# A change to a kernel

A Trainium2 kernel in raw Bass. Each change is traced through the code before it is run; then its result is given, and at the end why.

## The inputs

From the reference program:

~~~python
D_MODEL = 1024
BATCH = 1
SEQ = 512
DEPTH = 1
CHUNK = 64
QUERY_BLOCK = 2 * CHUNK
SB_HEADS = 8
SB_HEAD_DIM = 64
SB_WIDTH = SB_HEADS * SB_HEAD_DIM
CONV_GROUPS = 8
CONV_WIDTH = D_MODEL // 2
CONV_K = 3
N_BRANCHES = 2
IN_WIDTH = 3 * SB_WIDTH + 3 * CONV_WIDTH + N_BRANCHES * D_MODEL
PEER_HEADS = 8
PEER_QUERY_DIM = 256
PEER_HALF = PEER_QUERY_DIM // 2
N_KEYS = 128
N_EXPERTS = N_KEYS * N_KEYS
PEER_TOPK = 16
PEER_TOKEN_BLOCK = 128
RMS_EPS = 1e-6
kernel_name = 'hybrid_stickbreak_shortconv_peer'
_drawn_inputs = setup_inputs
def setup_inputs(seed: int = 0) -> dict:
    key = jax.random.key(seed)
    ks = jax.random.split(key, 16)
    f32 = jnp.float32
    nrm = lambda k, shape, s: jax.random.normal(k, shape, f32) * s
    return {
        'x': nrm(ks[0], (BATCH, SEQ, D_MODEL), 1.0),
        'norm_mix': 1.0 + nrm(ks[1], (DEPTH, D_MODEL), 0.02),
        'w_in': nrm(ks[2], (DEPTH, D_MODEL, IN_WIDTH), D_MODEL ** -0.5),
        'conv_w': nrm(ks[3], (DEPTH, CONV_K, 1, CONV_WIDTH), CONV_K ** -0.5),
        'conv_b': nrm(ks[4], (DEPTH, CONV_WIDTH), 0.01),
        'w_branch_a': nrm(ks[5], (DEPTH, SB_WIDTH, D_MODEL), SB_WIDTH ** -0.5),
        'w_branch_b': nrm(ks[6], (DEPTH, CONV_WIDTH, D_MODEL), CONV_WIDTH ** -0.5),
        'w_out': nrm(ks[7], (DEPTH, D_MODEL, D_MODEL), D_MODEL ** -0.5),
        'norm_ffn': 1.0 + nrm(ks[8], (DEPTH, D_MODEL), 0.02),
        'w_q': nrm(ks[9], (DEPTH, D_MODEL, PEER_HEADS * PEER_QUERY_DIM), D_MODEL ** -0.5),
        'sub_keys': nrm(ks[10], (DEPTH, PEER_HEADS, 2, N_KEYS, PEER_HALF), PEER_HALF ** -0.5),
        'expert_u': nrm(ks[11], (DEPTH, N_EXPERTS, D_MODEL), D_MODEL ** -0.5),
        'expert_v': nrm(ks[12], (DEPTH, N_EXPERTS, D_MODEL), PEER_HEADS ** -0.5),
        'final_norm': 1.0 + nrm(ks[13], (D_MODEL,), 0.02),
    }
def setup_inputs(seed=0):
    import zlib
    import numpy as np
    out = dict(_drawn_inputs(seed))
    spreads = {}
    factors = {'conv_b': 4.98, 'final_norm': 7.535, 'norm_ffn': 2.675}
    for name, (base, spread) in spreads.items():
        noise = np.random.default_rng([zlib.crc32(name.encode()), seed]).standard_normal(out[name].shape)
        drawn = base * np.exp(spread * noise) if base else spread * noise
        out[name] = __import__('jax').numpy.asarray(drawn.astype(out[name].dtype))
    for name, factor in factors.items():
        out[name] = (out[name] * factor).astype(out[name].dtype)
    return out
~~~

## The kernel

This version passes the check below. Parts that the changes do not touch are left out, as marked.

~~~python
from contextlib import ExitStack
import numpy as np
import concourse.bass as bass
from concourse import mybir
F = mybir.dt.float32
R = mybir.dt.float32r
U32 = mybir.dt.uint32
ALU = mybir.AluOpType
ACT = mybir.ActivationFunctionType
X = mybir.AxisListType.X
ds = bass.ds
P = 128
T = 512
D = 1024
NB = T // P
C = D // P
SBW = 512
CW = 512
HEADS = 8
# ... lines 20 to 22 left out
KEYS = 128
LISTS = 16
TOPK = 16
# ... lines 26 to 29 left out
PRIMED = 1
# ... lines 31 to 38 left out
DT = DB * P
SPARSE = NB - 1
SLOTS = HEADS * TOPK
STEPS = KEYS
# ... lines 43 to 46 left out
    def put(self, name, kb, shape, dt=F):
        return self.nc.alloc_sbuf_tensor_at(name, shape, dt, offset=self.base + int(kb * KB))
def mix_program(nc, sem, psum, m, a, acc, sT, const, u_raw, u_in, u_view, ut_full, score, rank, gain, st):
# ... lines 50 to 92 left out
    S = {n: sem(n) for n in (
        "rows_in key_in sq_done var_ready root_ready xn_ready vec_T vec_in xT_full xT_hi xT_lo "
        "vT_full v_ready z_full z_copied abs_done soft_done sp_ready sp_hi sp_lo t_full "
        "t_used arg_ready att_ready av_full av_hi av_lo cv_y cv_hi cv_lo "
        "mg_sum mg_hi mg_lo oT_full x_added sum_consts xn_more scales "
        "key_T key_ready s_full s_out gain_in consts vchain vmax conv wcol made raw_b").split()}
# ... lines 99 to 111 left out
    def mix_sync(sp_):
# ... lines 113 to 127 left out
        sp_.dma_start(gain[:], a["norm_ffn"].broadcast_to([P, D])).then_inc(S["gain_in"], 16)
# ... lines 129 to 142 left out
        for i in range(3):
            sp_.dma_start(u_raw[i][:].unsqueeze(1), u_view[:, i:i + 1, :]).then_inc(u_in[i], 16)
    def mix_gpsimd(pool):
# ... lines 146 to 161 left out
        def split(slot, r):
            pool.wait_ge(w_hi[slot], r + 1)
            nc.gpsimd.tensor_tensor(wl[slot][:], raw[slot][:], wh[slot][:].bitcast(F),
                                    ALU.subtract).then_inc(w_lo[slot], 1)
# ... lines 166 to 174 left out
    def mix_tensor(pe):
        def chunk(out, slot, hi, lo, i, at, first, last):
            for n, (w, x) in enumerate(((wh, hi), (wh, lo), (wl, hi))):
                done = nc.tensor.matmul(out, w[slot][:, at, :], x[:, i, :],
# ... lines 179 to 194 left out
        def norm_project(first, r, parts):
            ring = len(nb_ring)
            for ready, more, blocks in parts[:-1]:
                pe.wait_ge(S["xn_ready"], ready)
# ... lines 199 to 204 left out
            for c in range(C):
# ... lines 206 to 208 left out
                if c == 0:
                    ready, more, blocks = parts[-1]
                    pe.wait_ge(S["xn_ready"], ready)
# ... lines 212 to 261 left out
        def pair(p, r, before=None):
# ... lines 263 to 281 left out
        def gated(r, before=None):
# ... lines 283 to 331 left out
        def score_list(slot, i):
            pe.wait_ge(taken[slot], i + (L4 + C // 2 + 1))
            pe.wait_ge(S["s_out"], i * 2 + PRIMED)
            at = slice(i * 2 + slot, i * 2 + slot + 1) if isinstance(i, int) else ds(i * 2 + slot, 1)
# ... lines 336 to 349 left out
        last.then_inc(ut_full[0], 1)
# ... lines 351 to 353 left out
    def mix_scalar(act):
# ... lines 355 to 369 left out
        def softplus_hi(p, e):
            act.wait_ge(S["sp_ready"], p * 2 + e + 1)
            nc.scalar.activation(sph[:, e, :], sp[:, e, :], ACT.Copy).then_inc(S["sp_hi"], 1)
# ... lines 373 to 375 left out
        def attention_hi(p):
            act.wait_ge(S["av_full"], p + 1)
            nc.scalar.activation(ath[:, ds(p, 1), :] if not isinstance(p, int) else ath[:, p:p + 1, :],
                                 av[:], ACT.Copy).then_inc(S["av_hi"], 1)
# ... lines 380 to 382 left out
        def high(slot, r):
            act.wait_ge(raw_in[slot], r * 16 + 16)
            act.wait_ge(tile_done[slot], r)
            nc.scalar.activation(wh[slot][:], raw[slot][:], ACT.Copy).then_inc(w_hi[slot], 1)
# ... lines 387 to 403 left out
        nc.scalar.activation(xn[:, NB - 1, 0:T], acc[:, NB - 1, 0:T], ACT.Copy, scale=rs[:, NB - 1:NB]).then_inc(S["xn_more"], 1)
# ... lines 405 to 408 left out
        def conv_hi(t):
            at = slice(t, t + 1) if isinstance(t, int) else ds(t, 1)
            act.wait_ge(S["cv_y"], t + 1)
            nc.scalar.activation(cvh[:, at, :], cy[:].unsqueeze(1), ACT.Copy).then_inc(S["cv_hi"], 1)
        def pair(p, r, before=None):
# ... lines 414 to 440 left out
        def gated(r, c, before=None):
# ... lines 442 to 456 left out
            at = slice(c, c + 1) if isinstance(c, int) else ds(c, 1)
            act.wait_ge(S["mg_sum"], c + 1)
            nc.scalar.activation(mgh[:, at, :], ga[:].unsqueeze(1), ACT.Copy).then_inc(S["mg_hi"], 1)
            act.wait_ge(S["mg_lo"], c + 1)
        gated(R0, 0, before=PAIRS - 1)
        with act.Fori(R0 + 1, L4) as r:
            gated(r, r - R0)
        def take_keys(g):
            act.wait_ge(S["key_T"], g + 1)
            nc.scalar.activation(keyT[:, 4 * g:4 * g + 4, :], zt[1 + g % 2][:], ACT.Copy).then_inc(S["key_ready"], 1)
# ... lines 467 to 487 left out
        for b in range(NB // 2, NB):
            nc.scalar.activation(xn[:, b, 0:T], acc[:, b, 0:T], ACT.Copy, scale=rs[:, b:b + 1]).then_inc(S["xn_more"], 1)
# ... lines 490 to 494 left out
        def copy_list(i, slot):
            act.wait_ge(S["s_full"], i * 2 + (slot + 1 + PRIMED))
            at = slice(i * 2 + slot, i * 2 + slot + 1) if isinstance(i, int) else ds(i * 2 + slot, 1)
            nc.scalar.activation(score[:, :, at, :], zt[slot][:].rearrange("p (b o k) -> p b o k", b=NB, o=1),
                                 ACT.Copy).then_inc(S["s_out"], 1)
# ... lines 500 to 520 left out
    def mix_vector(dve):
        done = [0]
        def chain(ins):
            done[0] += 1
            ins.then_inc(S["vchain"], 1)
            dve.wait_ge(S["vchain"], done[0])
        def scales(nth, blocks):
            va, r, t = (x[:, blocks] for x in (var, rs, tmp))
            nc.vector.tensor_scalar(va, ss[:, 0, blocks], 1.0 / D, EPS, ALU.mult, ALU.add).then_inc(S["var_ready"], 1)
# ... lines 530 to 534 left out
            nc.vector.tensor_tensor(r, r, t, ALU.mult).then_inc(S["scales"], 1)
            dve.wait_ge(S["scales"], nth)
        def scaled(b, columns):
            nc.vector.tensor_scalar(xn[:, b, columns], acc[:, b, columns], rs[:, b:b + 1], None,
                                    ALU.mult).then_inc(S["xn_ready"], 1)
        def squares(half, blocks, columns):
            for b in blocks:
                nc.vector.scalar_tensor_tensor(scrap[:, b, columns], acc[:, b, columns], 1.0, acc[:, b, columns], ALU.mult,
                                               ALU.mult, accum_out=ss[:, half, b:b + 1]).then_inc(S["sq_done"], 1)
        def norm_lo(first, gain):
            for c in range(C):
                dve.wait_ge(S["xT_hi"], first + c + 1)
                nc.vector.scalar_tensor_tensor(xl[:, c, :], nb_ring[c % 4][:], vecs[:, gain + c:gain + c + 1],
                                               xh[:, c, :].bitcast(F), ALU.mult,
                                               ALU.subtract).then_inc(S["xT_lo"], 1)
# ... lines 550 to 553 left out
        for g in range(2):
            dve.wait_ge(S["sq_done"], 2 * g + 2)
            scales(g + 1, slice(2 * g, 2 * g + 2))
            if g == 0:
                scaled(0, slice(0, D))
                scaled(1, slice(0, D))
            else:
                scaled(2, slice(0, T))
                scaled(2, slice(T, D))
                scaled(3, slice(T, D))
# ... lines 564 to 570 left out
        def wide(mask):
            return mask[:].unsqueeze(1).broadcast_to([P, 2, P])
        def magnitudes(p, e):
            dve.wait_ge(S["z_copied"], p * 2 + e + 1)
            nc.vector.scalar_tensor_tensor(sp[:, e, :], z[:, e, :], -1.0, z[:, e, :], ALU.mult,
                                           ALU.max).then_inc(S["abs_done"], 1)
        def soft(p, e):
# ... lines 578 to 581 left out
            for part in diagonals(sp, e):
                last = nc.vector.tensor_tensor(part, part, wide(causal), ALU.mult)
            last.then_inc(S["sp_ready"], 1)
        def soft_lo(p, e):
            dve.wait_ge(S["sp_hi"], p * 2 + e + 1)
            nc.vector.tensor_tensor(spl[:, e, :], sp[:, e, :], sph[:, e, :].bitcast(F), ALU.subtract).then_inc(S["sp_lo"], 1)
        def arguments(p):
            for e in range(2):
                dve.wait_ge(S["t_full"], p * 2 + e + 1)
                for b, n in enumerate((T, T, ZW - 2 * T)):
                    last = nc.vector.tensor_tensor(z[:, e, b * T:b * T + n], z[:, e, b * T:b * T + n],
                                                   zt[b][:, 0:n], ALU.subtract)
# ... lines 594 to 598 left out
        def attention_lo(p):
            dve.wait_ge(S["av_hi"], p + 1)
            at = slice(p, p + 1) if isinstance(p, int) else ds(p, 1)
            nc.vector.tensor_tensor(atl[:, at, :], av[:].unsqueeze(1), ath[:, at, :].bitcast(F),
                                    ALU.subtract).then_inc(S["av_lo"], 1)
        wcol = m.put("wcol", 198.5, [P, 4])
        def convolve(t):
# ... lines 606 to 609 left out
            at = slice(t, t + 1) if isinstance(t, int) else ds(t, 1)
            nc.vector.tensor_copy(wcol[:].unsqueeze(2), cols[:, :, at]).then_inc(S["wcol"], 1)
# ... lines 612 to 614 left out
            nc.vector.tensor_tensor(cz[:, 2:2 + T], pj[2][:], cc[:], ALU.mult).then_inc(taken[2], 1)
            dve.wait_ge(taken[2], t * 2 + 2)
            step(1, nc.vector.tensor_scalar(cy[:], cz[:, 2:2 + T], wcol[:, 2:3], wcol[:, 3:4], ALU.mult, ALU.add))
            step(2, nc.vector.scalar_tensor_tensor(cy[:], cz[:, 1:1 + T], wcol[:, 1:2], cy[:], ALU.mult, ALU.add))
            step(3, nc.vector.scalar_tensor_tensor(cy[:], cz[:, 0:T], wcol[:, 0:1], cy[:], ALU.mult, ALU.add))
            nc.vector.tensor_tensor(cy[:], cy[:], cb[:], ALU.mult).then_inc(S["cv_y"], 1)
            dve.wait_ge(S["cv_hi"], t + 1)
            nc.vector.tensor_tensor(cvl[:, at, :], cy[:].unsqueeze(1), cvh[:, at, :].bitcast(F),
                                    ALU.subtract).then_inc(S["cv_lo"], 1)
        def pair(p, before=None):
# ... lines 625 to 640 left out
        with dve.Fori(0, C) as c:
            dve.wait_ge(taken[1], c + (PAIRS + CT + 1))
            dve.wait_ge(tile_done[2], c + (PAIRS + CT + 1))
            nc.vector.tensor_tensor(gb[:], gb[:], zt[0][:], ALU.mult)
            nc.vector.tensor_tensor(ga[:], ga[:], pj[2][:], ALU.mult).then_inc(taken[2], 1)
# ... lines 646 to 648 left out
            nc.vector.tensor_tensor(mgl[:, ds(c, 1), :], ga[:].unsqueeze(1), mgh[:, ds(c, 1), :].bitcast(F),
                                    ALU.subtract).then_inc(S["mg_lo"], 1)
        def add_out(c):
            dve.wait_ge(S["oT_full"], c + 1 + PRIMED)
            part = acc[:, :, slice(c * P, c * P + P) if isinstance(c, int) else ds(c * P, P)]
# ... lines 654 to 658 left out
        squares(0, range(NB), slice(0, D - 2 * P))
# ... lines 660 to 662 left out
        squares(1, range(NB // 2), slice(D - 2 * P, D))
        dve.wait_ge(S["sq_done"], 3 * NB)
        chain(nc.vector.tensor_tensor(ss[:, 0, :], ss[:, 0, :], ss[:, 1, :], ALU.add))
        scales(3, slice(0, NB))
        for b in range(NB // 2):
            scaled(b, slice(0, T))
        for b in range(NB):
            scaled(b, slice(T, D))
        norm_lo(C, C)
        dve.wait_ge(S["gain_in"], 16)
        for h in range(HEADS - 1):
            dve.wait_ge(S["s_out"], h * 2 + 2 + PRIMED)
            for k in range(12 if h < HEADS - 2 else AHEAD):
# ... lines 676 to 678 left out
def rank_stage(nc, sem, m, score):
    left = m.put("left", 168, [P, 2, 2, KEYS])
    cand = m.put("cand", 170, [P, 2, TOPK, TOPK])
    cleft = m.put("cleft", 172, [P, 2, TOPK, TOPK])
    top = m.put("top", 174, [P, 2, 2, TOPK])
    pos = m.put("pos", 174.25, [P, 2, TOPK], U32)
    best = m.put("best", 175, [P, 2, HEADS, TOPK])
    picks = m.put("picks", 176, [P, 2, HEADS, 4, TOPK], U32)
    ranked = sem("ranked")
    EACH = 33
    best8, rest8 = slice(0, 8), slice(8, 16)
    flat_c, flat_l = (t[:].rearrange("p u x y -> p u (x y)") for t in (cand, cleft))
    def rank(dve, g, k):
        if g < HEADS:
            of = [(SPARSE, g, 0), (0, g, 1)]
            both_best, both_picks = best[:, :, g, :], picks[:, :, g, :, :]
        else:
            b, h = 1 + (g - HEADS) // PAIRS, 2 * ((g - HEADS) % PAIRS)
            of = [(b, h, b - 1), (b, h + 1, b - 1)]
            both_best, both_picks = best[:, b - 1, h:h + 2, :], picks[:, b - 1, h:h + 2, :, :]
        v, n0 = nc.vector, EACH * g
        parts = [(i, q, score[:, b, 2 * h + q, :], picks[:, s, h, 2 + q, :]) for i, (b, h, s) in enumerate(of) for q in range(2)]
        bests = [best[:, s, h, :] for b, h, s in of]
        if k == 0:
            for i, q, row, _ in parts:
                v.max(top[:, i, q, best8], row).then_inc(ranked, 1)
        elif k == 1:
            dve.wait_ge(ranked, n0 + 4)
            for i, q, row, place in parts:
                v.max_index(place[:, best8], top[:, i, q, best8], row).then_inc(ranked, 1)
        elif k == 2:
            for i, q, row, _ in parts:
                v.match_replace(left[:, i, q, :], top[:, i, q, best8], row, NEG).then_inc(ranked, 1)
        elif k == 3:
            dve.wait_ge(ranked, n0 + 12)
            for i, q, _, _ in parts:
                v.max(top[:, i, q, rest8], left[:, i, q, :]).then_inc(ranked, 1)
        elif k == 4:
            dve.wait_ge(ranked, n0 + 16)
            for i, q, _, place in parts:
                v.max_index(place[:, rest8], top[:, i, q, rest8], left[:, i, q, :]).then_inc(ranked, 1)
        elif k == 5:
            v.tensor_tensor(cand[:], top[:, :, 0, :].unsqueeze(3).broadcast_to([P, 2, TOPK, TOPK]),
                            top[:, :, 1, :].unsqueeze(2).broadcast_to([P, 2, TOPK, TOPK]), ALU.add).then_inc(ranked, 1)
        elif k == 6:
            dve.wait_ge(ranked, n0 + 21)
            for i in range(2):
                v.max(bests[i][:, best8], flat_c[:, i, :]).then_inc(ranked, 1)
        elif k == 7:
            dve.wait_ge(ranked, n0 + 23)
            for i in range(2):
                v.match_replace(flat_l[:, i, :], bests[i][:, best8], flat_c[:, i, :], NEG).then_inc(ranked, 1)
        elif k == 8:
            for i in range(2):
                v.max_index(pos[:, i, best8], bests[i][:, best8], flat_c[:, i, :]).then_inc(ranked, 1)
        elif k == 9:
            dve.wait_ge(ranked, n0 + 25)
            for i in range(2):
                v.max(bests[i][:, rest8], flat_l[:, i, :]).then_inc(ranked, 1)
        elif k == 10:
            dve.wait_ge(ranked, n0 + 29)
            for i in range(2):
                v.max_index(pos[:, i, rest8], bests[i][:, rest8], flat_l[:, i, :]).then_inc(ranked, 1)
        elif k == 11:
            dve.wait_ge(ranked, n0 + 31)
            v.tensor_single_scalar(both_picks[:, :, 0, :], pos[:], 4, ALU.logical_shift_right).then_inc(ranked, 1)
            v.tensor_single_scalar(both_picks[:, :, 1, :], pos[:], TOPK - 1, ALU.bitwise_and).then_inc(ranked, 1)
    return rank, ranked, EACH, best, picks
G4 = 4
ROUNDS = KEYS // G4 // 2
FIRST, EVERY = 12, 36
EACH_BLOCK = P // 8
BATCHES = DT // 8
def hot_step(k):
    return FIRST + EVERY * (k // EACH_BLOCK) + 2 * (k % EACH_BLOCK) + 2
HOT = {hot_step(k): k for k in range(BATCHES)}
# ... lines 755 to 761 stand in the diff
GATED_OUT = {8: SPARSE, 11: 0}
for _b in range(1, DB):
    _n0 = FIRST + EVERY * _b
    KEYED[_b] = (_n0 - 9, _n0 - 7, _n0 - 5, _n0 - 3)
    GATED_IN[_n0 - 10] = (_b,)
# ... lines 767 to 785 stand in the diff
        k = x % RING if x < SLOTS else (x - SLOTS) % RING_D
        before = users.setdefault(k, [])
        plan.append((k, before[-1] + 1 if before else 0, len(before) + 1))
        before.append(x)
    return plan
PLAN = ring_plan()
def experts_program(nc, sem, psum, m, a, acc, sT, const, score, rank_of, gain, st, hd, gd, raw, u_in, u_view, ut_full, shared, out):
    rank, ranked, EACH, best, picks = rank_of
    scores_out, last_tile, tiles = shared
    ident, iota = const["ident"], const["iota"]
    xh, xl = sT
    uh = [m.put(f"uh{i}", 84 + 4 * i, [P, C, P], R) for i in range(2)]
    ul = [m.put(f"ul{i}", 92 + 4 * i, [P, C, P], R) for i in range(2)]
    hb = [m.put(f"hb{i}", 108 + 1.5 * i, [P, DT]) for i in range(2)]
# ... lines 800 to 807 stand in the diff
    gate_lo = m.put("gate_lo", 184.5, [P, DT])
    x3 = m.put("x3", 16, [P, C, T])[:, :, DT:T]
    acc3 = acc[:, SPARSE, :].rearrange("p (c f) -> p c f", c=C)
    index = m.put("index", 111, [P, SLOTS], U32)
    weight = m.put("weight", 111.5, [P, SLOTS])
    dots = m.put("dots", 186, [P, SLOTS])
    gate3 = m.put("gate3", 186.5, [P, SLOTS])
    ring = [m.put(f"ring{i}", kb, [P, D]) for i, kb in enumerate((187.75, 191.75, 195.75, 199.75, 203.75, 104, 180))]
    v_raw = [m.put(f"v_raw{i}", 52 + 16 * i, [P, G4, D]) for i in range(2)]
    vh = [m.put(f"vh{i}", kb, [P, G4, D], R) for i, kb in enumerate((112, 84))]
    vl = [m.put(f"vl{i}", kb, [P, G4, D], R) for i, kb in enumerate((128, 16))]
    dh = [m.put(f"dh{i}", kb, [P, G4, DT]) for i, kb in enumerate((144, 168))]
    dg = [m.put(f"dg{i}", kb, [P, DT // 32, G4, 32]) for i, kb in enumerate((150, 174))]
    wh = [m.put(f"dwh{i}", kb, [P, G4, DT], R) for i, kb in enumerate((156, 32))]
    wl = [m.put(f"dwl{i}", kb, [P, G4, DT], R) for i, kb in enumerate((162, 38))]
    fnorm = m.put("fnorm", 100, [P, D])
    fst = m.put("fst", 44, [P, 4, NB])
    ss, var, rs, tmp = (fst[:, i, :] for i in range(4))
    utp = psum[:, 6 * T:8 * T], psum[:, 0:2 * T]
    zb = [psum[:, (5 - i) * T:(6 - i) * T] for i in range(2)]
    gp = psum[:, 2 * T:4 * T]
    sums = [psum[:, i * T:(i + 1) * T] for i in range(2 * DB)]
    ut_hi, ut_lo, u_mm, h_done, h_out, hot_ready, hot_hi, hot_lo, g_full = (
# ... lines 831 to 837 stand in the diff
    v_in, dg_in, dh_in, v_hi, v_lo, w_f, w_hi, w_lo, mm_done = (
        [sem(f"d_{n}{i}") for i in range(2)] for n in ("v_in", "g_in", "h_in", "v_hi", "v_lo", "w_f", "w_hi", "w_lo", "mm_done"))
    Z = {n: sem("d_" + n) for n in "fn_in sum_full sq root vchain normed out var added".split()}
    hv = hd.rearrange("i (r s) t -> i r s t", s=2)
    uv = u_view.rearrange("i (r s) d -> i r s d", s=4)
    vv = a["expert_v"][0].rearrange("(i r j) d -> i r (j d)", r=KEYS // G4, j=G4)
    hg = hd.rearrange("i (r j) t -> i r (j t)", j=G4)
    gv = gd.rearrange("b i (r x) -> i b r x", x=G4 * 32)
    HALF = STEPS // 2
    ORDER = {SPARSE: 0, 0: 1, 1: 2, 2: 3}
    def experts_sync(sp_):
        for free in (*ut_full, *u_mm, *h_done, *g_full, S["g_evac"], S["g_sum"], *v_lo, *w_lo):
            sp_.sem_inc(free, PRIMED)
        for free in (*h_out, S["g_out"]):
            sp_.sem_inc(free, PRIMED * 16)
        def load(r, buffers=range(4)):
            for s in buffers:
                sp_.wait_ge(ut_full[s % 2], r * 2 + s // 2)
                sp_.dma_start(raw[s][:].unsqueeze(1), uv[:, ds(r, 1), s, :]).then_inc(u_in[s], 16)
        def load_rows(s, at):
            sp_.dma_start(v_raw[s][:].rearrange("p j d -> p (j d)").unsqueeze(1), vv[:, at, :]).then_inc(v_in[s], 16)
        def load_part(s, j):
            sp_.dma_start(v_raw[s][:, j:j + 1, :], vv[:, s:s + 1, j * D:(j + 1) * D]).then_inc(v_part[s], 16)
        def send(q):
            sp_.wait_ge(S["g_sum"], 8 * q + 8 + PRIMED)
            sp_.dma_start(gd[:, :, :].rearrange("b p x -> p b x")[:, q:q + 1, :],
                          grid[:].rearrange("p j n -> p (j n)").unsqueeze(1)).then_inc(S["g_out"], 16)
        def load_acts(s, at):
            sp_.dma_start(dh[s][:].rearrange("p j t -> p (j t)").unsqueeze(1), hg[:, at, :]).then_inc(dh_in[s], 16)
        def load_gates(s, at):
            sp_.dma_start(dg[s][:].rearrange("p b j n -> p b (j n)"),
                          gv[:, :, at, :].rearrange("p b o x -> p b (o x)")).then_inc(dg_in[s], 16)
        sp_.wait_ge(last_tile, tiles)
        load(0, range(3, 4))
        for r in range(1, STEPS // 4):
            load(r, range(2))
# ... lines 874 to 890 stand in the diff
        with sp_.Fori(1, ROUNDS) as r:
            for s in range(2):
                sp_.wait_ge(w_lo[s], r + PRIMED)
                load_acts(s, ds(r * 2 + s, 1))
                load_gates(s, ds(r * 2 + s, 1))
                sp_.wait_ge(v_lo[s], r + PRIMED)
                load_rows(s, ds(r * 2 + s, 1))
        for n, b in enumerate((SPARSE, *range(DB))):
            sp_.wait_ge(Z["normed"], n + 1)
            sp_.dma_start(out[0, b * P:(b + 1) * P, :], acc[:, b, :]).then_inc(Z["out"], 16)
        sp_.wait_ge(Z["out"], NB * 16)
    def experts_tensor(pe):
        def transposes(n, q=0):
            s = n % 2
            pe.wait_ge(u_in[n % 4], q * 16 + (n // 4 * 16 + 16))
            pe.wait_ge(ut_lo[s], q * 2 + n // 2)
            for c in range(C):
                last = nc.tensor.transpose(utp[s][:, c * P:(c + 1) * P], raw[n % 4][:, c * P:(c + 1) * P], ident[:])
            last.then_inc(ut_full[s], 1)
        def products(n, q=0):
            s = n % 2
            pe.wait_ge(ut_lo[s], q * 2 + (n // 2 + 1))
            pe.wait_ge(h_done[s], q * 2 + (n // 2 + PRIMED))
            for c in range(C):
                for i, (w, x) in enumerate(((uh, xh), (uh, xl), (ul, xh))):
                    last = nc.tensor.matmul(zb[s][:, 0:DT], w[s][:, c, :], x[:, c, 0:DT],
# ... lines 917 to 921 left out
        def turn(b):
            pe.wait_ge(S["sel_ready"], b + 1)
            pe.wait_ge(S["g_evac"], b * (P // 4) + PRIMED)
            for n, bank in enumerate((gp[:, 0:P], gp[:, P:2 * P], gp[:, T:T + P])):
                last = nc.tensor.transpose(bank, sel[:, ORDER[b] % 2, n, :], ident[:])
            last.then_inc(S["selT_full"], 1)
        def spread(x, q=0):
            s, half = x // 2 % 2, x % 2
            if half == 0:
# ... lines 931 to 934 left out
            for n in range(4):
                at = 4 * half + n
                last = nc.tensor.matmul(gp[:, n * 2 * P:(n + 1) * 2 * P], hot[s][:, at, 0, :],
                                        hot[s][:, at, 1:3, :].rearrange("p g k -> p (g k)"), start=True, stop=True)
            last.then_inc(g_full[s], 1)
        with pe.Fori(0, FIRST // 4) as q:
            for n in range(4):
                step(n, q)
        for b in range(DB):
            n0 = FIRST + EVERY * b
# ... lines 945 to 952 left out
        for n in range(FIRST + EVERY * DB, STEPS - 1):
            step(n)
        products(STEPS - 1)
        def down(s, r, first=False, final=False):
            pe.wait_ge(v_lo[s], r + 1 + PRIMED)
            pe.wait_ge(w_lo[s], r + 1 + PRIMED)
            for k in range(2 * DB):
                b, half = k // 2, k % 2
                if first and k >= 4:
                    pe.wait_ge(h_done[5 - k], HALF + PRIMED)
                for j in range(G4):
                    for n, (w, v) in enumerate(((wh, vh), (wh, vl), (wl, vh))):
                        last = nc.tensor.matmul(sums[k], w[s][:, j, b * P:(b + 1) * P],
                                                v[s][:, j, half * T:(half + 1) * T],
                                                start=(first and j == 0 and n == 0),
                                                stop=(final and j == G4 - 1 and n == 2))
                if final:
                    last.then_inc(Z["sum_full"], 1)
# ... lines 971 to 975 left out
        with pe.Fori(1, ROUNDS - 1) as r:
            for s in range(2):
                down(s, r)
        down(0, ROUNDS - 1)
        down(1, ROUNDS - 1, final=True)
    def experts_scalar(act, last_list):
        def high(n):
            s, r = n % 2, n // 2
            act.wait_ge(ut_full[s], r + 1 + PRIMED)
            act.wait_ge(u_mm[s], r + PRIMED)
            nc.scalar.activation(uh[s][:].rearrange("p c f -> p (c f)"), utp[s], ACT.Copy).then_inc(ut_hi[s], 1)
        def gelu(n):
# ... lines 988 to 990 left out
            nc.scalar.activation(hb[s][:], zb[s][:, 0:DT], ACT.Gelu).then_inc(h_done[s], 1)
            act.wait_ge(h_done[s], r + 1 + PRIMED)
            act.dma_start(hv[:, r:r + 1, s, :], hb[s][:].unsqueeze(1)).then_inc(h_out[s], 16)
        def exps(*blocks):
            nc.scalar.preload_act_table_set("exp_and_others")
            for b in blocks:
                gates = sel[:, ORDER[b] % 2, 2, :]
                act.wait_ge(S["exp_in"], ORDER[b] + 1)
                nc.scalar.activation(gates, gates, ACT.Exp).then_inc(S["exp_out"], 1)
            nc.scalar.preload_act_table_set("gelu_and_others")
        def keep(b):
            act.wait_ge(S["selT_full"], b + 1)
            nc.scalar.activation(selT[:, :, b * P:(b + 1) * P], gp[:, 0:2 * P].rearrange("p (q t) -> p q t", q=2),
                                 ACT.Copy).then_inc(S["selT_in"], 1)
        def hi(k):
            s = k % 2
            act.wait_ge(S["hot_eq"], k + 1)
            for n in range(8):
                t = 8 * k + n
                last = nc.scalar.activation(hot[s][:, n, 1, :], hot[s][:, n, 2, :].bitcast(F), ACT.Copy,
                                            scale=gate_hi[:, t:t + 1].bitcast(F))
            last.then_inc(hot_hi[s], 1)
        def evac(x):
            k, half = x // 2, x % 2
            act.wait_ge(g_full[k % 2], k // 2 * 2 + half + 1 + PRIMED)
            if x >= 2:
                act.wait_ge(S["g_sum"], x - 1 + PRIMED)
            nc.scalar.activation(parts[half][:].rearrange("p n g k -> p (n g k)"), gp, ACT.Copy).then_inc(S["g_evac"], 1)
        def rows_hi(s, r):
            if isinstance(r, int) and r == 0:
                act.wait_ge(v_part[s], G4 * 16)
# ... lines 1022 to 1027 stand in the diff
        high(0)
        last_list()
        for n in range(STEPS):
            if n + 1 < STEPS:
                high(n + 1)
            if n in HOT:
                hi(HOT[n])
            gelu(n)
            if n in EXPS:
                exps(*EXPS[n])
            if n in SPREAD:
                evac(SPREAD[n])
            if n - FIRST in range(0, EVERY * DB, EVERY):
# ... lines 1041 to 1051 stand in the diff
            for s in range(2):
# ... lines 1053 to 1058 stand in the diff
            nc.scalar.activation(rs[:, b:b + 1], var[:, b:b + 1], ACT.Sqrt).then_inc(Z["root"], 1)
        nc.scalar.preload_act_table_set("sqrt_and_others")
        act.wait_ge(S["row_used"], 2 * SLOTS)
        norm(0, SPARSE)
        for b in range(DB):
            act.wait_ge(Z["added"], 2 * b + 2)
            norm(b + 1, b)
    def experts_gpsimd(pool):
        tables = a["expert_u"][0], a["expert_v"][0]
        def fetch(x):
            k, used, _ = PLAN[x]
            if used:
                pool.wait_ge(S["row_used"], used)
            if k == 5:
                pool.wait_ge(ut_full[1], HALF + PRIMED)
            nc.gpsimd.indirect_dma_start(
                out=ring[k][:], out_offset=None, in_=tables[x // SLOTS],
                in_offset=bass.IndirectOffsetOnAxis(ap=index[:, x % SLOTS:x % SLOTS + 1], axis=0),
            ).then_inc(row_in[k], 16)
        def lo(k):
# ... lines 1079 to 1081 left out
            nc.gpsimd.tensor_tensor(low_, low_.bitcast(F), gate_lo[:, 8 * k:8 * k + 8].unsqueeze(2).broadcast_to([P, 8, KEYS]),
                                    ALU.mult).then_inc(hot_lo[s], 1)
# ... lines 1084 to 1090 left out
        for n in range(STEPS):
            if n == 7:
                pool.wait_ge(S["index_ready"], 1)
                for x in range(RING):
                    fetch(x)
            elif n > 7:
# ... lines 1097 to 1100 left out
            if n in HOT:
                lo(HOT[n])
        for x in range(RING + rows_done(126), 2 * SLOTS):
            fetch(x)
    def experts_vector(dve):
        def low(n):
            s, r = n % 2, n // 2
            dve.wait_ge(ut_hi[s], r + 1)
            nc.vector.tensor_tensor(ul[s][:].rearrange("p c f -> p (c f)"), utp[s],
                                    uh[s][:].rearrange("p c f -> p (c f)").bitcast(F), ALU.subtract).then_inc(ut_lo[s], 1)
        def keys(b, p):
            half, q, nth = slice(p // 2 * 4, p // 2 * 4 + 4), p % 2, ORDER[b] * 4 + p
            of = picks[:, 0 if b == SPARSE or b == 1 else 1, half, :, :]
            view = eq[:].rearrange("p (h k) x -> p h k x", h=HEADS // 2)
            all_ = [P, HEADS // 2, TOPK, TOPK]
            if p == 0:
                dve.wait_ge(ranked, EACH * {SPARSE: 8, 0: 8, 1: 12, 2: 16}[b])
            if nth:
                dve.wait_ge(S["found"], nth)
            nc.vector.tensor_tensor(view, of[:, :, q, :].unsqueeze(3).broadcast_to(all_),
                                    iota[:, 0:TOPK].unsqueeze(1).unsqueeze(1).broadcast_to(all_),
                                    ALU.is_equal).then_inc(S["eq_hot"], 1)
            dve.wait_ge(S["eq_hot"], nth + 1)
            nc.vector.tensor_tensor(view, view, of[:, :, 2 + q, :].unsqueeze(2).broadcast_to(all_),
                                    ALU.mult).then_inc(S["eq_key"], 1)
            dve.wait_ge(S["eq_key"], nth + 1)
            nc.vector.tensor_reduce(sel[:, ORDER[b] % 2, q, p // 2 * 64:p // 2 * 64 + 64], eq[:], X,
                                    ALU.add).then_inc(S["found"], 1)
        def address():
            dve.wait_ge(S["found"], 4)
            nc.vector.scalar_tensor_tensor(index[:], sel[:, 0, 0, :], float(KEYS), sel[:, 0, 1, :], ALU.mult,
                                           ALU.add).then_inc(S["index_ready"], 1)
        def gate_in(b):
            gates = sel[:, ORDER[b] % 2, 2, :].rearrange("p (h k) -> p h k", h=HEADS)
            of = best[:, 0 if b == SPARSE or b == 1 else 1]
            nc.vector.tensor_tensor(gates, of, of[:, :, 0:1].broadcast_to([P, HEADS, TOPK]), ALU.subtract).then_inc(S["exp_in"], 1)
        def gate_out(b):
            n = ORDER[b]
            gates = sel[:, n % 2, 2, :].rearrange("p (h k) -> p h k", h=HEADS)
            dve.wait_ge(S["exp_out"], n + 1)
            nc.vector.tensor_reduce(total[:, 0, :], gates, X, ALU.add).then_inc(S["gate_norm"], 1)
            dve.wait_ge(S["gate_norm"], 2 * n + 1)
            nc.vector.reciprocal(total[:, 1, :], total[:, 0, :]).then_inc(S["gate_norm"], 1)
            dve.wait_ge(S["gate_norm"], 2 * n + 2)
            to = gate3[:].rearrange("p (h k) -> p h k", h=HEADS) if b == SPARSE else gates
            scaled = nc.vector.tensor_tensor(to, gates, total[:, 1, :].unsqueeze(2).broadcast_to([P, HEADS, TOPK]), ALU.mult)
            if b != SPARSE:
                dve.wait_ge(S["found"], 4 * n + 4)
                scaled.then_inc(S["sel_ready"], 1)
            else:
                scaled.then_inc(S["weighed"], 1)
        def split_gates(b):
            cols = slice(b * P, (b + 1) * P)
            dve.wait_ge(S["selT_full"], b + 1)
            nc.vector.tensor_copy(gate_hi[:, cols], gp[:, T:T + P]).then_inc(S["gate_split"], 1)
            dve.wait_ge(S["gate_split"], 2 * b + 1)
            nc.vector.tensor_tensor(gate_lo[:, cols], gp[:, T:T + P], gate_hi[:, cols].bitcast(F), ALU.subtract).then_inc(S["gate_split"], 1)
            dve.wait_ge(S["gate_split"], 2 * b + 2)
            dve.wait_ge(S["selT_in"], b + 1)
        def one_hots(k):
            s, cols = k % 2, slice(8 * k, 8 * k + 8)
            keys_ = iota[:].unsqueeze(1).broadcast_to([P, 8, KEYS])
            dve.wait_ge(g_full[s], k // 2 * 2 + PRIMED)
            nc.vector.tensor_tensor(hot[s][:, :, 2, :], selT[:, 1, cols].unsqueeze(2).broadcast_to([P, 8, KEYS]), keys_,
                                    ALU.is_equal).then_inc(S["hot_eq"], 1)
            nc.vector.tensor_tensor(hot[s][:, :, 0, :], selT[:, 0, cols].unsqueeze(2).broadcast_to([P, 8, KEYS]), keys_,
                                    ALU.is_equal).then_inc(hot_ready[s], 1)
        def row(x):
            slot, _, uses = PLAN[x]
            at = ring[slot][:].rearrange("p (c f) -> p c f", c=C)
            k = x % SLOTS
            dve.wait_ge(row_in[slot], uses * 16)
            if x < SLOTS:
                nc.vector.scalar_tensor_tensor(at, at, 1.0, x3, ALU.mult, ALU.mult,
                                               accum_out=dots[:, k:k + 1]).then_inc(S["row_used"], 1)
            else:
                if x > SLOTS:
                    dve.wait_ge(S["row_used"], x)
                nc.vector.scalar_tensor_tensor(acc3, at, weight[:, k:k + 1], acc3, ALU.mult, ALU.add).then_inc(S["row_used"], 1)
# ... lines 1180 to 1185 stand in the diff
        def weights(s, r):
            dve.wait_ge(dh_in[s], r * 16 + 16)
            dve.wait_ge(dg_in[s], r * 16 + 16)
            w = dh[s][:].rearrange("p j (b n) -> p j b n", n=32)
            nc.vector.tensor_tensor(w, w, dg[s][:].rearrange("p b j n -> p j b n"), ALU.mult).then_inc(w_f[s], 1)
        for n in range(STEPS):
            low(n)
            if n < 3:
                if n == 0:
                    dve.wait_ge(scores_out, LISTS + PRIMED)
                for k in range((AHEAD, 13, 19)[n], (13, 19, 24)[n]):
                    rank(dve, HEADS - 2 + k // 12, k % 12)
            elif n == 3:
                nc.vector.scalar_tensor_tensor(x3, acc3, st[:, 3, SPARSE:SPARSE + 1], gain[:].rearrange("p (c f) -> p c f", c=C),
                                               ALU.mult, ALU.mult).then_inc(S["x3_ready"], 1)
            for b in (1, 2):
                t = n - (FIRST + EVERY * b - 34)
                if 0 <= t < 24:
                    for i in range(2 * t - 2, 2 * t + 2) if t % 2 else ():
                        rank(dve, 4 + 4 * b + i // 12, i % 12)
            if n in KEY_STEP:
                keys(*KEY_STEP[n])
            for b in GATED_IN.get(n, ()):
                gate_in(b)
            if n == KEYED[SPARSE][3]:
                dve.wait_ge(S["x3_ready"], 1)
                address()
            if n in GATED_OUT:
                gate_out(GATED_OUT[n])
            if n - FIRST - 1 in range(0, EVERY * DB, EVERY):
                split_gates((n - FIRST - 1) // EVERY)
            if n in HOT:
                one_hots(HOT[n])
# ... lines 1219 to 1234 stand in the diff
                dve.wait_ge(S["weighed"], 2)
            for x in range(rows_done(127 + z - 1), rows_done(127 + z)):
                row(x)
        for x in range(rows_done(127 + 2 * ROUNDS - 1), 2 * SLOTS):
            row(x)
        done = [0]
        def chain(ins):
            done[0] += 1
            ins.then_inc(Z["vchain"], 1)
            dve.wait_ge(Z["vchain"], done[0])
        def norm_out(n, b):
            va, r, t = (x[:, b:b + 1] for x in (var, rs, tmp))
            dve.wait_ge(Z["sq"], n + 1)
            nc.vector.tensor_scalar(va, ss[:, b:b + 1], 1.0 / D, EPS, ALU.mult, ALU.add).then_inc(Z["var"], 1)
            dve.wait_ge(Z["root"], n + 1)
            chain(nc.vector.reciprocal(r, r))
            chain(nc.vector.tensor_tensor(t, r, r, ALU.mult))
            chain(nc.vector.tensor_tensor(t, t, va, ALU.mult))
            chain(nc.vector.tensor_scalar(t, t, -0.5, 1.5, ALU.mult, ALU.add))
            chain(nc.vector.tensor_tensor(r, r, t, ALU.mult))
            nc.vector.scalar_tensor_tensor(acc[:, b, :], acc[:, b, :], r, fnorm[:], ALU.mult,
                                           ALU.mult).then_inc(Z["normed"], 1)
        dve.wait_ge(Z["fn_in"], 16)
        norm_out(0, SPARSE)
        for k in range(2 * DB):
            if k % 2 == 0 and k:
                norm_out(k // 2, k // 2 - 1)
            b, half = k // 2, k % 2
            dve.wait_ge(Z["sum_full"], k + 1)
            part = acc[:, b, half * T:(half + 1) * T]
            nc.vector.tensor_tensor(part, part, sums[k], ALU.add).then_inc(Z["added"], 1)
# ... lines 1266 to 1268 left out
def layer(nc, a, out):
    ctx = ExitStack()
    with ctx:
        def sem(name):
            return ctx.enter_context(nc.semaphore(name))
        psum = ctx.enter_context(nc.psum_tensor("psum", [P, 8 * T], F))
        banks = [psum[:, i * T:(i + 1) * T] for i in range(8)]
        m = Map(nc, (nc.sbuf_base + 63) // 64 * 64)
        acc = m.put("acc", 0, [P, NB, D])
# ... lines 1278 to 1283 left out
        gain = m.put("gain", 203.75, [P, D])
        hd = nc.dram_tensor("expert_act", (P, KEYS, DT), F).ap()
        gd = nc.dram_tensor("expert_gate", (DT // 32, P, KEYS * 32), F).ap()
        u_raw = [m.put(f"u_raw{i}", kb, [P, D]) for i, kb in enumerate((100, 104, 136, 140))]
        u_in = [sem(f"u_in{i}") for i in range(4)]
        u_view = a["expert_u"][0].rearrange("(i j) d -> i j d", j=KEYS)
        ut_full = [sem(f"ut_full{i}") for i in range(2)]
        rank_of = rank_stage(nc, sem, m, score)
        mix, *shared = mix_program(nc, sem, banks, m, a, acc, sT, const, u_raw, u_in, u_view, ut_full, score, rank_of[0], gain, st)
        experts = experts_program(nc, sem, psum, m, a, acc, sT, const, score, rank_of, gain, st, hd, gd, u_raw, u_in, u_view,
                                  ut_full, shared, out)
# ... lines 1295 to 1315 left out
_INS = ["x", "norm_mix", "w_in", "conv_w", "conv_b", "w_branch_a", "w_branch_b", "w_out", "norm_ffn", "w_q",
        "sub_keys", "expert_u", "expert_v", "final_norm"]
def kernel(**inputs):
# ... lines 1319 to 1326 left out
    out = nc.dram_tensor("out_0", (1, T, D), F, kind="ExternalOutput").ap()
# ... lines 1328 to 1330 left out
~~~

## The check

Each version is built for the chip and then run in the instruction-level simulator with its race detector on. The run must end, and the outputs must be finite and agree with the reference within bounds. A version can fail by a data race, a semaphore race, a deadlock, NaN or inf, wrong values, a read of memory that it has not written, or a refusal by the build. The simulator fills memory that was never written with NaN and refuses most reads of bytes that still belong to an earlier tile. The race detector takes semaphore waits and drains, with what follows from them, as order. Queue order serves between TensorE's matmuls and transposes, except in the row-tile case below; on another engine it does not order a compute instruction's write after an earlier compute instruction's read, whatever the distance. It also counts as data races, when nothing orders them, two engines on one PSUM bank and 32-partition quadrant, reads included; two matmuls from different row tiles of one tiling mode into one bank and quadrant; and two Pool instructions in which different Q7 cores both read or both write the same 16 partitions, the cores being counted from each operand's start partition. A wait on an engine's compute instruction covers its earlier compute instructions. Most reads of SBUF or PSUM bytes last written under another tensor's name are refused, padding included.

## Change 1, to the kernel above

~~~diff
--- before.py
+++ after.py
@@ -755,7 +755,7 @@
 SPREAD = {hot_step(k) + 2 + h: 2 * k + h for k in range(BATCHES) for h in range(2)}
 GATHER = {hot_step(k) + 3 + h: 2 * k + h for k in range(BATCHES) for h in range(2)}
 SEND = {hot_step(4 * q + 3) + 4: q for q in range(BATCHES // 4)}
-V_EARLY = 22
+AHEAD_AT = (12, 13, 14, 15, 19, 20, 22, 23)
 KEYED = {SPARSE: (3, 4, 5, 6), 0: (7, 8, 9, 10)}
 GATED_IN = {4: (SPARSE, 0)}
 EXPS = {7: (SPARSE, 0)}
@@ -767,19 +767,23 @@
     EXPS[_n0 - 8] = (_b,)
     GATED_OUT[_n0 - 2] = _b
 KEY_STEP = {n: (b, p) for b, steps in KEYED.items() for p, n in enumerate(steps)}
+IN_UP = 120
 def rows_of(n):
     t = (n - FIRST - 2) % EVERY
-    if n < 11 or n in KEY_STEP:
+    if n < 11 or n in KEY_STEP or n > 125:
         return 0
-    if n in HOT or n in GATED_OUT or n in (FIRST + 1, FIRST + EVERY + 1):
+    if n in HOT or n in GATED_OUT or n == FIRST + 1 or n > 123:
         return 1
     if FIRST + 2 <= n < FIRST + 2 + EVERY + 24 and t < 24:
         return t % 4 // 3
-    return 2
+    if n > FIRST + EVERY * 2 and (n % 8 == 7 or n > 117 and n % 2):
+        return 1
+    return 3 if FIRST < n < FIRST + EVERY * 2 and t > 32 and t < 35 else 2
 def rows_done(n):
     if n < 128:
-        return min(SLOTS, sum(rows_of(i) for i in range(n + 1)))
-    return SLOTS + (n - 127) * SLOTS // (2 * ROUNDS)
+        return min(IN_UP, sum(rows_of(i) for i in range(n + 1)))
+    z = n - 127
+    return IN_UP + 4 * z if z <= 2 else SLOTS + (z - 2) * SLOTS // (2 * ROUNDS - 2)
 def ring_plan():
     plan, users = [], {}
     for x in range(2 * SLOTS):
@@ -800,8 +804,8 @@
     grid = m.put("grid", 112, [P, KEYS, 32])
     parts = [m.put(f"parts{i}", 128 + 4 * i, [P, 4, 2, KEYS]) for i in range(2)]
     hot = [m.put(f"hot{i}", 144 + 12 * i, [P, 8, 3, KEYS], R) for i in range(2)]
-    sel = m.put("sel", 52, [P, 2, 3, HEADS * TOPK])
-    total = m.put("total", 55, [P, 2, HEADS])
+    sel = m.put("sel", 80, [P, 2, 3, HEADS * TOPK])
+    total = m.put("total", 83, [P, 2, HEADS])
     eq = m.put("eq", 76, [P, HEADS * TOPK // 2, TOPK])
     selT = m.put("selT", 180, [P, 2, DT])
     gate_hi = m.put("gate_hi", 183, [P, DT], R)
@@ -831,7 +835,7 @@
         [sem(f"{n}{i}") for i in range(2)] for n in (
             "ut_hi", "ut_lo", "u_mm", "h_done", "h_out", "hot_ready", "hot_hi", "hot_lo", "g_full"))
     S = {n: sem(n) for n in (
-        "eq_hot eq_key found index_ready exp_in exp_out gate_norm sel_ready selT_full selT_in gate_split hot_eq "
+        "v_half eq_hot eq_key found index_ready exp_in exp_out gate_norm sel_ready selT_full selT_in gate_split hot_eq "
         "g_evac g_sum g_out x3_ready row_used dot_act weighed").split()}
     v_part = [sem(f"v_part{i}") for i in range(2)]
     row_in = [sem(f"row_in{i}") for i in range(RING_D)]
@@ -874,17 +878,20 @@
             if 4 * r - 4 in SEND:
                 send(SEND[4 * r - 4])
             load(r, range(2, 4))
-            if V_EARLY <= r < V_EARLY + 2 * G4:
-                if r == V_EARLY:
+            if r in AHEAD_AT:
+                i = AHEAD_AT.index(r)
+                if i in (0, G4):
+                    sp_.wait_ge(ranked, EACH * (12 + i))
+                elif i == G4 + 2:
                     sp_.wait_ge(S["selT_full"], DB)
-                load_part(*divmod(r - V_EARLY, G4))
-        for s in range(2):
-            load_acts(s, slice(s, s + 1))
+                load_part(*divmod(i, G4))
+        load_acts(0, slice(0, 1))
         sp_.wait_ge(S["g_out"], (DT // 32 + PRIMED) * 16)
-        for s in range(2):
-            load_gates(s, slice(s, s + 1))
+        load_gates(0, slice(0, 1))
         for s in range(2):
             sp_.wait_ge(ut_full[s], HALF + PRIMED)
+        load_acts(1, slice(1, 2))
+        load_gates(1, slice(1, 2))
         sp_.dma_start(fnorm[:], a["final_norm"].unsqueeze(0).broadcast_to([P, D])).then_inc(Z["fn_in"], 16)
         for s in range(2):
             sp_.wait_ge(h_out[s], (HALF + PRIMED) * 16)
@@ -1022,6 +1029,10 @@
             else:
                 act.wait_ge(v_in[s], r * 16)
             nc.scalar.activation(vh[s][:], v_raw[s][:], ACT.Copy).then_inc(v_hi[s], 1)
+        def first_rows_hi(half, done):
+            at = slice(2 * half, 2 * half + 2)
+            act.wait_ge(v_part[0], G4 * 16)
+            nc.scalar.activation(vh[0][:, at, :], v_raw[0][:, at, :], ACT.Copy).then_inc(done, 1)
         def weights_hi(s, r):
             act.wait_ge(w_f[s], r + 1)
             nc.scalar.activation(wh[s][:], dh[s][:], ACT.Copy).then_inc(w_hi[s], 1)
@@ -1041,11 +1052,11 @@
                 keep((n - FIRST) // EVERY)
             if n == STEPS - 4:
                 act.wait_ge(S["g_out"], (DT // 32 + PRIMED) * 16)
-                rows_hi(0, 0)
+                first_rows_hi(0, S["v_half"])
+            if n == STEPS - 3:
+                first_rows_hi(1, v_hi[0])
             if n == STEPS - 2:
                 weights_hi(0, 0)
-        act.wait_ge(S["row_used"], SLOTS)
-        nc.scalar.activation(dots[:], dots[:], ACT.Gelu).then_inc(S["dot_act"], 1)
         rows_hi(1, 0)
         weights_hi(1, 0)
         for r in range(1, ROUNDS):
@@ -1053,6 +1064,9 @@
                 act.wait_ge(mm_done[s], r)
                 rows_hi(s, r)
                 weights_hi(s, r)
+                if 2 * r + s == 3:
+                    act.wait_ge(S["row_used"], SLOTS)
+                    nc.scalar.activation(dots[:], dots[:], ACT.Gelu).then_inc(S["dot_act"], 1)
         def norm(n, b):
             nc.scalar.activation(psum[:, 6 * T:8 * T], acc[:, b, :], ACT.Square, accum_out=ss[:, b:b + 1]).then_inc(Z["sq"], 1)
             act.wait_ge(Z["var"], n + 1)
@@ -1180,6 +1194,10 @@
         def rows_lo(s, r):
             dve.wait_ge(v_hi[s], r + 1)
             nc.vector.tensor_tensor(vl[s][:], v_raw[s][:], vh[s][:].bitcast(F), ALU.subtract).then_inc(v_lo[s], 1)
+        def first_rows_lo(half, ready):
+            at = slice(2 * half, 2 * half + 2)
+            dve.wait_ge(ready, 1)
+            return nc.vector.tensor_tensor(vl[0][:, at, :], v_raw[0][:, at, :], vh[0][:, at, :].bitcast(F), ALU.subtract)
         def weights_lo(s, r):
             dve.wait_ge(w_hi[s], r + 1)
             nc.vector.tensor_tensor(wl[s][:], dh[s][:], wh[s][:].bitcast(F), ALU.subtract).then_inc(w_lo[s], 1)
@@ -1219,16 +1237,17 @@
             for x in range(rows_done(n - 1), rows_done(n)):
                 row(x)
             if n == STEPS - 3:
+                first_rows_lo(0, S["v_half"])
+            elif n == STEPS - 2:
                 weights(0, 0)
-            if n == STEPS - 2:
-                dve.wait_ge(ut_full[1], HALF + PRIMED)
-                rows_lo(0, 0)
+            elif n == STEPS - 1:
+                first_rows_lo(1, v_hi[0]).then_inc(v_lo[0], 1)
         weights_lo(0, 0)
         for z in range(1, 2 * ROUNDS):
             weights(z % 2, z // 2)
             rows_lo(z % 2, z // 2)
             weights_lo(z % 2, z // 2)
-            if z == 1:
+            if z == 3:
                 dve.wait_ge(S["dot_act"], 1)
                 dve.wait_ge(S["weighed"], 1)
                 nc.vector.tensor_tensor(weight[:], dots[:], gate3[:], ALU.mult).then_inc(S["weighed"], 1)
~~~

### Trace

1. Hunks in order.
   - `AHEAD_AT` replaces `V_EARLY`.
   - `rows_of`/`rows_done` get new counts: at most `IN_UP = 120` rows in the first loop, 4 each at z = 1 and 2, the rest from z = 3.
   - `sel` moves 52→80 KB and `total` 55→83 KB.
   - New semaphore `v_half`.
   - SP loads `v_raw` parts earlier behind `ranked` waits; acts and gates of slot 1 load later.
   - ScalarE splits the first `vh[0]` copy into halves. The Gelu on `dots`, with its `row_used` wait, moves to r=1, s=1.
   - VectorE splits `vl[0]` into halves, drops `ut_full[1]`, and moves the `weight` product from z=1 to z=3.

2. Space of `sel` and `total`. `sel` is 2·3·128·4 = 3072 B, so 80..83 KB; `total` is 64 B at 83 KB. `eq` is 64·16·4 = 4096 B, so 76..80 KB; `uh0` starts at 84. These three do not overlap. All lie inside `v_raw[1]` (68..84 KB): part 2 is `eq`, part 3 is `sel` and `total`. The placement of `score` is in left-out lines. The earliest `sel` writer, `keys(SPARSE, 0)` at n=3, first waits `ranked` ≥ 264.

3. Early part loads. Index i=0 (r=12) waits `ranked` ≥ 33·12 = 396, reached on VectorE at n=37. SP has issued raw tiles through n=51 by then, so no cycle arises. Index i=4 (r=19) waits 528, reached at n=73, with tiles through 79 issued. Index i=6 (r=22) waits `selT_full` ≥ 3, and `divmod(6, 4)` = (1, 2), the `eq` part. PE's `turn(2)` waits `sel_ready` 3, which follows `found` ≥ 16 and the last read of `total`. That chain covers `eq`, `sel` and `total`.

4. First halves of `vh[0]`/`vl[0]`. `vh[0]` is 112..128 KB, the bytes of `grid`; ScalarE waits `g_out` ≥ 13·16 = 208 before writing. `vl[0][:, 0:2]` is 128..136 KB, the bytes of `parts`. The last `send` waits `g_sum` ≥ 97, then `g_out`, ScalarE and `v_half` follow, so VectorE's write is ordered.

5. Second half of `vl[0]`: 136..144 KB, which is `u_raw[2]` and `u_raw[3]`. Does dropping `dve.wait_ge(ut_full[1], HALF + PRIMED)` expose the transposes of tiles 126 and 127? It is written at n=127, after `low(127)` waits `ut_hi[1]` ≥ 64. ScalarE's `high(127)` had waited `ut_full[1]` ≥ 65, and PE's in-order transposes cover 126. The removed wait is replaced by this chain.

6. SP tail. `load_acts(1)` and `load_gates(1)` now follow the `ut_full` waits, which need only PE's transposes. `weights(1, 0)` at z=1 waits `dh_in[1]` and `dg_in[1]` ≥ 16. No cycle.

7. Row schedule. `rows_done(127)` ≤ 120, `rows_done(128)` = 124, `rows_done(129)` = 128, `rows_done(130)` = 128 + 128//30 = 132, `rows_done(158)` = 128 + 29·128//30 = 251, and the tail runs 251..255. Each x occurs once. ScalarE waits `row_used` ≥ 128 after `weights_hi(1, 1)`; VectorE supplied `w_f[1]` and all 128 rows before its `dot_act` wait at z=3. No deadlock, and `weight` precedes row 128.

8. What do rows 120..127 read? `row(x)` for x < SLOTS reads `x3`, which is `m.put("x3", 16, [P, C, T])[:, :, DT:T]`: the last 128 floats of each 2 KiB chunk in 16..32 KB. `vl[1]` comes from `enumerate((128, 16))`: 4·1024·4 = 16384 B at 16 KB, so all of 16..32 KB. Formerly ScalarE waited `row_used` ≥ SLOTS before `rows_hi(1, 0)`, which kept every `x3` read ahead of `vl[1]`. That wait is removed from this place.

9. Run z=1 on VectorE: `weights(1, 0)`; `rows_lo(1, 0)` writes all of `vl[1]`; `weights_lo(1, 0)`; then row(120) to row(123) read `x3`. Those bytes now hold low parts of `expert_v` rows. Is the write even ordered with that read? Row 120 waits only for its `row_in` DMA, fetched on earlier `row_used` counts. `weights_lo` waits `w_hi[1]` ≥ 1, which ScalarE issues after `w_f[1]`, incremented by `weights(1, 0)` before `rows_lo`. Nothing waits on `v_lo[1]` on VectorE, directly or through another engine: PE's `down(1, 0)` needs it, but `mm_done` only gates ScalarE at r=1. The Trainium skill's Vector engine page states that the pipeline DRAIN does not make a same-engine read-after-write safe; a semaphore is the usual order. So the `vl[1]` write and the `x3` read are unordered.

10. Is the earlier direction covered, rows up to 119 against the `vl[1]` write? `rows_of` gives 0 for n > 125, and `weights(0, 0)` at n=126 follows those rows. Its `w_f[0]` releases `weights_hi(0, 0)`, then `rows_hi(1, 0)`, whose `v_hi[1]` VectorE waits for. That part closes.

11. The other direction at z=3: `rows_lo(1, 1)` overwrites 16..32 KB after rows 124..127 read it at z=2. It waits `v_hi[1]` ≥ 2. ScalarE's `rows_hi(1, 1)` follows `mm_done[1]` ≥ 1 and `weights_hi(0, 1)`, which waits `w_f[0]` ≥ 2, incremented at the start of z=2, before those rows. Neither covers rows 124..127. That is a write after an unordered read on VectorE, a second race on the same bytes.

12. Ring slots briefly. Slot 6 (180..184 KB) is first fetched at x=134, behind waits up to `row_used` ≥ 128 on Pool, later than the gate readers. Slot 5 keeps its `ut_full[1]` wait. No new fault there.

13. Weighing. The `x3`/`vl[1]` overlap is certain on every schedule: eight rows read overwritten bytes. It can surface as an unordered write/read pair, as a refused read of bytes under another name, or as wrong dot products. The unordered pair and the foreign read meet at the same instruction, row 120, and a further race follows at z=3. The forecast is a data race, with the refused read as the close alternative.

Verdict before the run: it fails with a data race (chance of passing: 3 in 100).

### Result

The version failed with a data race.

~~~text
RaceCondition: Single-core race (core 0)
READ(x3_131) without proper synchronization with prior op WRITE(vl1_148) which is DVE instruction #1160, but this READ is only synchronized with DVE instructions through #1159.
Prior Instruction I-9302 : DVE TensorTensor wait:S[d_v_hi1]>=1 out=[dt.float32r@vl1_148_set:[[4096, 128], [1, 4096]]] in=[dt.float32@v_raw1_144_set:[[4096, 128], [1, 4096]], dt.float32@vh1_146_set:[[4096, 128], [1, 4096]]] op=AluOpType.subtract  update:S[d_v_lo1]++1
Current Instruction I-9306 : DVE TensorScalarPtr wait:S[row_in0]>=400 out=[dt.float32@ring0_136_set:[[1024, 128], [1, 1024]], dt.float32@dots_134_set+120:[[128, 128], [1, 1]]] in=[dt.float32@ring0_136_set:[[1024, 128], [1, 1024]], 1, dt.float32@x3_131_set+384:[[4096, 128], [512, 8], [1, 128]]] op0=AluOpType.mult reverse0=False op1=AluOpType.mult reverse1=False apply_transpose=False is_tensor_scalar_addr=False is_scalar_tensor_tensor=True is_tensor_tensor_scan=False negate_second_output=False  update:S[row_used]++1
~~~

## Trying a fix

Steps 8 and 9 found it: DVE instruction #1160, `rows_lo(1, 0)`, writes `vl1`; I-9306 is row 120 (`row_in0` ≥ 400, `dots` offset 120) reading `x3`. Waiting alone would keep wrong values, so rows 120 to 127 must finish before that write, also removing step 11's race.

~~~diff
--- before.py
+++ after.py
@@ -1246,4 +1246,8 @@
         for z in range(1, 2 * ROUNDS):
             weights(z % 2, z // 2)
+            if z == 1:
+                for x in range(rows_done(127), SLOTS):
+                    row(x)
+                dve.wait_ge(S["row_used"], SLOTS)
             rows_lo(z % 2, z // 2)
             weights_lo(z % 2, z // 2)
@@ -1253,5 +1257,5 @@
                 nc.vector.tensor_tensor(weight[:], dots[:], gate3[:], ALU.mult).then_inc(S["weighed"], 1)
                 dve.wait_ge(S["weighed"], 2)
-            for x in range(rows_done(127 + z - 1), rows_done(127 + z)):
+            for x in range(max(SLOTS, rows_done(127 + z - 1)), rows_done(127 + z)):
                 row(x)
         for x in range(rows_done(127 + 2 * ROUNDS - 1), 2 * SLOTS):
~~~

All reads of `x3` now precede `vl[1]`, and `row_used` ≥ 128 orders them. The later loop is empty at z=1 and z=2 and starts at row 128 at z=3, so each row occurs once. Pool's fetches for rows up to 127 need only earlier rows, so no cycle is expected. The delayed Gelu stays at z=3. The remaining risk is a hidden fault in the later `dots` or ring use, which looks small. Chance of passing: 86 in 100.

The patched version passed the check.

The run confirms that finishing rows 120 to 127 before `rows_lo(1, 0)`, with `row_used` ≥ 128 between, passes the check; the patched version was not run on a chip. This cures the fault, since the reads see `x3` itself. The price is the split of four rows each at z=1 and z=2. Right after `weights_lo(0, 0)` would be another place. The wait and the reordering were not tested apart.

## Why change 1 failed

The deciding rule is the checker's: queue order on VectorE does not order a read after a write, nor a write after an earlier read. Before the change `act.wait_ge(S["row_used"], SLOTS)` stood ahead of `rows_hi(1, 0)`, whose `v_hi[1]` VectorE awaits.

A chip would be harmed: even in strict program order the failing code gives rows 120..127 low parts of `expert_v` instead of `x3`. That was not run.

The trace in hindsight. Steps 8 and 9 decided it, and both hold. Recounted: `ut_full[1]` ≥ 65, `g_out` ≥ 208, `ranked` 396 and 528, `rows_done(158)` = 251 all hold. Step 12 rests on `RING` and `RING_D`, whose definitions are not printed. The try's sentence on Pool's fetches rests on `RING` too, and on lines 1097 to 1100, which are left out; the passing run shows no deadlock there. Step 11's second race was not reached by the failing run; the patched version lacks it, since rows 124..127 now also run before `rows_lo(1, 0)`. The result settles step 13's open point: the unordered pair was reported, not a refused read.

To carry over. When work is moved past a phase boundary and its closing wait moves with it, list every buffer the moved work still reads, find which later-phase tile takes those bytes, and check that its first write, on whichever engine, is still ordered after those reads.
